# A change to a kernel

A Trainium2 kernel in raw Bass. Each change is traced through the code before it is run; then its result is given, and at the end why.

## The inputs

From the reference program:

~~~python
D_MODEL = 1024
BATCH = 1
SEQ = 2048
DEPTH = 2
DEC_BATCH = 8
DEC_SEQ = 4
PAST_LEN = 2048
PAGE_SIZE = 128
FOX_HEAD_DIM = 128
FOX_HEADS = D_MODEL // FOX_HEAD_DIM
FOX_WIDTH = FOX_HEADS * FOX_HEAD_DIM
Q_BLOCK = 128
N_MEM = 256
X_HEADS = 4
X_HEAD_DIM = 128
X_WIDTH = X_HEADS * X_HEAD_DIM
POOL_WINDOWS = (2, 4, 8, 16)
POOL_GROUPS = len(POOL_WINDOWS)
POOL_WIDTH = D_MODEL
POOL_GC = POOL_WIDTH // POOL_GROUPS
POOL_HIST = max(POOL_WINDOWS) - 1
BRANCH_WIDTH = FOX_WIDTH + X_WIDTH
FOX_IN = 3 * FOX_WIDTH + FOX_HEADS + X_WIDTH + BRANCH_WIDTH
POOL_IN = POOL_WIDTH + X_WIDTH + BRANCH_WIDTH
EPS = 1e-6
kernel_name = 'hybrid_fox_pool_memxattn_step'
_drawn_inputs = setup_inputs
def setup_inputs(seed: int = 0) -> dict:
    key = jax.random.key(seed)
    ks = jax.random.split(key, 20)
    f32 = jnp.float32
    n_pages = PAST_LEN // PAGE_SIZE
    n_used = DEC_BATCH * n_pages
    n_pool = n_used + (n_used + 3) // 4
    def nrm(k, shape, s=1.0):
        return s * jax.random.normal(k, shape, f32)
    page_table = jax.random.permutation(ks[9], n_pool)[:n_used].reshape(DEC_BATCH, n_pages).astype(jnp.int32)
    return {
        'x_prompt': nrm(ks[0], (BATCH, SEQ, D_MODEL)),
        'x_sample': nrm(ks[1], (DEC_BATCH, DEC_SEQ, D_MODEL)),
        'mem_prompt': nrm(ks[2], (BATCH, N_MEM, D_MODEL)),
        'cache_fox_k': nrm(ks[3], (n_pool, PAGE_SIZE, FOX_HEADS, FOX_HEAD_DIM)),
        'cache_fox_v': nrm(ks[4], (n_pool, PAGE_SIZE, FOX_HEADS, FOX_HEAD_DIM)),
        'cache_fox_logf': jax.nn.log_sigmoid(nrm(ks[5], (n_pool, PAGE_SIZE, FOX_HEADS)) + 4.0),
        'cache_mem_k': nrm(ks[6], (DEPTH, DEC_BATCH, N_MEM, X_HEADS, X_HEAD_DIM)),
        'cache_mem_v': nrm(ks[7], (DEPTH, DEC_BATCH, N_MEM, X_HEADS, X_HEAD_DIM)),
        'state_pool': nrm(ks[8], (DEC_BATCH, POOL_HIST, POOL_WIDTH)),
        'page_table': page_table,
        'norm_pre': 1.0 + nrm(ks[10], (DEPTH, D_MODEL), 0.1),
        'norm_post': 1.0 + nrm(ks[11], (DEPTH, D_MODEL), 0.1),
        'mem_norm': 1.0 + nrm(ks[12], (DEPTH, D_MODEL), 0.1),
        'w_mem_kv': nrm(ks[13], (DEPTH, D_MODEL, 2 * X_WIDTH), D_MODEL ** -0.5),
        'fox_w_in': nrm(ks[14], (D_MODEL, FOX_IN), D_MODEL ** -0.5),
        'fox_b_f': nrm(ks[15], (FOX_HEADS,), 0.01),
        'pool_w_in': nrm(ks[16], (D_MODEL, POOL_IN), D_MODEL ** -0.5),
        'pool_w_group': nrm(ks[17], (POOL_GROUPS, POOL_GC, POOL_GC), POOL_GC ** -0.5),
        'pool_scale': 1.0 + nrm(ks[18], (POOL_WIDTH,), 0.1),
        'w_out': nrm(ks[19], (DEPTH, BRANCH_WIDTH, D_MODEL), BRANCH_WIDTH ** -0.5),
    }
def setup_inputs(seed=0):
    import zlib
    import numpy as np
    out = dict(_drawn_inputs(seed))
    spreads = {}
    factors = {'fox_b_f': 21.467}
    for name, (base, spread) in spreads.items():
        noise = np.random.default_rng([zlib.crc32(name.encode()), seed]).standard_normal(out[name].shape)
        drawn = base * np.exp(spread * noise) if base else spread * noise
        out[name] = jnp.asarray(drawn.astype(out[name].dtype))
    for name, factor in factors.items():
        out[name] = (out[name] * factor).astype(out[name].dtype)
    return out
~~~

## The kernel

This version passes the check below. Parts that the changes do not touch are left out, as marked.

~~~python
from contextlib import ExitStack
import concourse.bass as bass
from concourse import mybir
from concourse.alu_op_type import AluOpType as ALU
F32 = mybir.dt.float32
F32R = mybir.dt.float32r
BF16 = mybir.dt.bfloat16
I32 = mybir.dt.int32
ACT = mybir.ActivationFunctionType
AX = mybir.AxisListType
ds = bass.ds
P = 128
D = 1024
KT = D // P
SEQ = 2048
NQ = SEQ // P
DB, TN = 8, 4
NS = DB * TN
# ... lines 19 to 21 left out
FH, XH, HD = 8, 4, 128
XW = XH * HD
BW = D + XW
NM = 256
PAGES = 16
# ... lines 27 to 29 left out
LOWEST = -3e38
# ... lines 31 to 33 left out
class Core:
# ... lines 35 to 41 left out
    def sb(self, name, shape, dt=F32):
        return self.room.enter_context(self.nc.sbuf_tensor(f"{name}_{self.tag}", shape, dt))
    def sem(self, name):
        free = self.nc.free_semaphores
        self.sems.append(self.nc.alloc_semaphore(f"{name}_{self.tag}", num=free[-1]))
        return self.sems[-1]
# ... lines 48 to 80 left out
    def when(self, tile):
        return lambda eng: self.landed(eng, tile)
# ... lines 83 to 86 left out
        for part in self.parts:
# ... lines 88 to 91 left out
        for part in self.parts:
# ... lines 93 to 103 left out
        at = self.chunks[ch][0]
        base = max(a for a in self.states if a <= at)
        return *self.states[base], at - base
def project_pass(nc, tag, const, banks, w, halves, columns, zT, bufs, rows, works, past_gates=None, left=None):
    N0, Q = len(columns), 4
    tiles = columns * 2
    NT = len(tiles)
# ... lines 111 to 125 left out
    sides, before, filled = [], [], [None, None]
# ... lines 127 to 132 left out
    with ExitStack() as s:
# ... lines 134 to 153 left out
        rows.landed = landed
        rows.last = [(z_out[t % 2], stored(t)) for t in (NT - 2, NT - 1)]
# ... lines 156 to 158 left out
        rows.tokens_landed = tokens_landed
# ... lines 160 to 178 left out
        def _(sp):
# ... lines 180 to 197 left out
            def store_tokens(n):
# ... lines 199 to 202 left out
                if width == P:
                    b = block0 + at // P
                    dst, src = prompt[b:b + count, :, head:head + 1, :].rearrange("n p o d -> p n (o d)"), tok[:, u, 0:count, :]
                else:
                    dst, src = sample.rearrange("b t h d -> (b t) h d")[:, head, :], tok[0:width, u, 0, :]
# ... lines 208 to 236 left out
        def _(pool):
            beside = Beside(works, "pool", pool)
            beside.advance(EARLY)
            if past_gates:
                pool.dma_start(ptab[:, :], page_table.rearrange("(o b) n -> o (b n)", o=1)).then_inc(pt_in, 16)
                pool.wait_ge(pt_in, 16)
                for b in range(DB):
                    with pool.Fori(0, PAGES) as n:
                        page = pool.value_load(ptab[0:1, ds(b * PAGES + n, 1)], min_val=0, max_val=logf_cache.shape[0] - 1)
# ... lines 246 to 325 left out
        def _(act):
            beside = Beside(works, "act", act)
            def evict(n):
                t, ch, part = jobs[n]
# ... lines 330 to 357 left out
def prompt_gates(nc, stack, room, const, bank, zT, f_row, bias_f, lf_prompt, cT, plan, ready, freed=()):
# ... lines 359 to 369 left out
    Z, ROUNDS = NQ // 2, 4
    ROUND0 = 8
    STEPS = ROUND0 + ROUNDS + 2
# ... lines 373 to 390 left out
        for sem, v in freed:
# ... lines 392 to 458 left out
    return Work(STEPS, plan, dict(sp=sp, pool=pool, pe=pe, act=act, dve=dve)), [(out_d, 32)]
# ... lines 460 to 464 left out
        self.base = nc.sbuf_usable_end // 32 * 32 - 4 * self.CC * 8
        spots = [self.base + 4 * self.CC * n for n in range(7, -1, -1)]
        def top(name, width, dt=F32):
# ... lines 468 to 504 left out
        return Work(3, plan, dict(sp=sp, act=act, dve=dve, pool=pool))
def fox_attention(nc, const, banks, zT, cT, bT, v_out, staging, output, chunk0, last_rows, cleared_late):
    ident, ones_r, mask = (const[n] for n in ("ident", "ones_r", "mask"))
    QB, NB, LAG, CK = 2, 3, 2, 4
# ... lines 509 to 513 left out
    S_BANKS, T_BANKS = banks[0:4], banks[4:6]
    OUT = [(banks[6 + n][:, 0:QW], banks[6 + n][:, QW:2 * QW]) for n in range(2)]
    with ExitStack() as s:
# ... lines 517 to 522 left out
        sc = c.sb("sc", [P, NB, SEQ])
        pT = c.sb("pT", [P, 2, NQ, QW])
        gate, mix = c.sb("gate", [P, 2, QW]), c.sb("mix", [P, 2, QW])
        mx, nm = c.sb("mx", [P, NB, 4]), c.sb("nm", [P, NB])
        rs, rr = c.sb("rs", [P, 2, QB]), c.sb("rr", [P, 2, QB])
# ... lines 528 to 541 left out
        s_done, s_used, nm_d, p_done = (c.sem(n) for n in ("scores_done", "scores_used", "maxima_ready", "exp_done"))
# ... lines 543 to 555 left out
        def splits(x):
            out = [(n, 0, ch) for ch, at in ((1, 1), (2, 3), (3, 6)) if x == at for n in range(2)]
            for n in range(2):
                for late in (0, 3):
                    h, rest = divmod(x - 4 - n - late, NQ)
# ... lines 561 to 563 left out
        def part(n, h, ch):
# ... lines 565 to 660 left out
        def _(pe):
            for x, qs, qt, product, _, _ in steps():
                n_parts = max(1, parts(qs, qt))
                for at in range(n_parts):
# ... lines 665 to 684 left out
                    if product is not None:
# ... lines 686 to 688 left out
                        late = 1 if half == 0 and n_parts > 1 else 0
# ... lines 690 to 719 left out
        def _(act):
# ... lines 721 to 729 left out
            for x, qs, qt, _, _, _ in steps():
# ... lines 731 to 740 left out
                if qs is not None:
# ... lines 742 to 745 left out
                    nc.scalar.activation(sc[:, qs % NB, 0:w], sc[:, qs % NB, 0:w], ACT.Exp, bias=nm[:, qs % NB:qs % NB + 1],
                                         accum_out=rs[:, J % 2, qs % QB:qs % QB + 1]).then_inc(p_done, 1)
# ... lines 748 to 752 left out
        def _(dve):
# ... lines 754 to 761 left out
            for x, qs, qt, _, jr, jm in steps():
# ... lines 763 to 785 left out
                for p in range(pieces[qs] if qs is not None else 0):
# ... lines 787 to 795 left out
                    nc.vector.tensor_tensor_reduce(out=sc[:, b, k0:k0 + w], in0=S_BANKS[g % 4][:, 0:w], in1=bias,
                                                   scale=1.0, scalar=LOWEST, op0=ALU.add, op1=ALU.max,
                                                   accum_out=mx[:, b, p:p + 1]).then_inc(s_used, 1)
# ... lines 799 to 811 left out
def memory_rows(nc, stack, room, tag, const, banks, mem, layers, plan):
    ident = const["ident"]
    NT = NM // P
    T_BANKS, O_BANKS = banks[0:2], banks[2:6]
# ... lines 816 to 830 left out
    STEPS = K0 + KT + 2
# ... lines 832 to 936 left out
    return Work(len(steps), plan, dict(sp=sp, pe=pe, act=act, dve=dve)), [(out, 16 * NT * len(layers)) for out in out_d]
def norm_rows(nc, stack, room, tag, const, banks, tiles, hold, gain, plan):
    ident = const["ident"]
    NT = len(tiles)
# ... lines 941 to 948 left out
    STEPS = NT + GAP + 2
# ... lines 950 to 956 left out
        _, rows, _, _, col, _ = tiles[t]
# ... lines 958 to 1028 left out
    return Work(STEPS, plan, dict(sp=sp, pe=pe, act=act, dve=dve)), lambda pe, n: pe.wait_ge(lo_d, 2 * n)
def memory_attention(nc, stack, room, tag, const, banks, zT, xq_row, gate_row, bT, k_mem, v_mem, plan, ready, freed=()):
    ident = const["ident"]
    NT = NM // P
    NCH, NU, NPAIR = NQ // 4, XH * NQ // 4, XH * NQ // 2
    S_BANKS, T_BANK, O_BANK = banks[0:2], banks[2], banks[3]
# ... lines 1035 to 1043 left out
    nm, rs, rr = (c.sb(n, [P, 2, 2]) for n in ("nm", "rs", "rr"))
    kv_in, kt_d, khi_d, klo_d = (c.sem(n) for n in ("kv_loaded", "k_transposed", "k_hi_done", "k_lo_done"))
# ... lines 1046 to 1048 left out
    s_done, nm_d, p_done, t_done, th_d, tl_d = (c.sem(n) for n in (
        "scores_done", "maxima_ready", "exp_done", "p_transposed", "pT_hi_done", "pT_lo_done"))
    rr_d, pn_d, o_done, mix_d = (c.sem(n) for n in ("row_inverse_ready", "p_normalised", "pv_done", "mix_ready"))
    LEAD, TAIL = 3, 7
    STEPS = LEAD + NPAIR + TAIL
    def at(U):
        half, rest = divmod(U, NU // 2)
# ... lines 1056 to 1063 left out
    def sp(sp):
        for i, pair, tr, u_q, u_g, u_o, u_m, u_s in steps():
# ... lines 1066 to 1077 left out
            if u_g is not None:
                U = u_g
# ... lines 1080 to 1152 left out
    def act(act):
        for i, pair, tr, u_q, u_g, u_o, u_m, u_s in steps():
# ... lines 1155 to 1169 left out
            if pair is not None:
                U = pair // 2
# ... lines 1172 to 1180 left out
    def dve(dve):
        for i, pair, tr, u_q, u_g, u_o, u_m, u_s in steps():
# ... lines 1183 to 1207 left out
            if u_m is not None:
                U = u_m
# ... lines 1210 to 1220 left out
    return Work(STEPS, plan, dict(sp=sp, pool=pool, pe=pe, act=act, dve=dve)), [(m, 16 * NU // 2) for m in mix_out]
def memory_sample(nc, stack, room, tag, const, banks, zT, q_row, gate_row, bT, k_mem, v_mem, plan, ready, freed=()):
    ident = const["ident"]
    CT, NT = 32, NM // P
    T_BANKS = banks[0:2]
    S_BANK, PT_BANK, O_BANK, X_BANK = ([b[:, 0:NM], b[:, NM:2 * NM]] for b in banks[2:6])
# ... lines 1227 to 1229 left out
    k_raw, v_raw = c.sb("k_raw", [P, 2, NT, XW]), c.sb("v_raw", [P, 2, NT, XW])
    kT = c.sb("kT", [P, 2, XH, NM])
    pb, pT = c.sb("pb", [P, 2, NM]), c.sb("pT", [P, 2, NT, P])
    o_sb = c.sb("o_sb", [P, 2, P])
    nm, rs, rr = (c.sb(n, [P, DB]) for n in ("nm", "rs", "rr"))
    zero_d, set_in, qx_d = (c.sem(n) for n in ("zeroed", "queries_loaded", "queries_placed"))
    k_in, v_in = ([c.sem(f"{n}{u}") for u in range(2)] for n in ("k_loaded", "v_loaded"))
    kt_d, ka_d, kv_d, s_done = (c.sem(n) for n in ("k_transposed", "kT_front_copied", "kT_back_copied", "scores_done"))
# ... lines 1238 to 1240 left out
    STEPS = DB + 6
    def batch(i, lag):
        b = i - 1 - lag
        return b if 0 <= b < DB else None
# ... lines 1245 to 1268 left out
        for sem, v in freed:
# ... lines 1270 to 1346 left out
    def dve(dve):
        for i in range(STEPS):
# ... lines 1349 to 1356 left out
            if b is not None:
                dve.wait_ge(kt_d, 2 * b + 2)
                if b >= 2:
                    dve.wait_ge(s_done, b - 1)
                nc.vector.tensor_copy(kT[:, b % 2, :, P:2 * P], T_BANKS[1][:, :].rearrange("p (h n) -> p h n", h=XH)).then_inc(kv_d, 1)
            b = batch(i, 3)
            if b is not None:
# ... lines 1364 to 1367 left out
                nc.vector.tensor_scalar(o_sb[:, b % 2, :], O_BANK[b % 2][:, 0:P], rr[:, b:b + 1], None, ALU.mult).then_inc(o_d, 1)
            b = batch(i, 1)
            if b is not None:
                dve.wait_ge(s_done, b + 1)
                nc.vector.tensor_reduce(nm[:, b:b + 1], S_BANK[b % 2], axis=AX.X, op=ALU.max, negate=True).then_inc(nm_d, 1)
            b = batch(i, 2)
            if b is not None:
                dve.wait_ge(p_d, b + 1)
                nc.vector.reciprocal(rr[:, b:b + 1], rs[:, b:b + 1]).then_inc(rr_d, 1)
            yield
    return Work(STEPS, plan, dict(sp=sp, pool=pool, pe=pe, act=act, dve=dve)), [(out_d, 16)]
class NextNorm:
    AT = (5, 8, 11)
    def __init__(self, const, states, gain, rows):
        self.ident, self.states, self.gain, self.rows = const["ident"], states, gain, rows
# ... lines 1383 to 1401 left out
    def act(self, act, t):
        nc, i = self.out.nc, self.tile(t, 1)
        if i is not None:
            act.wait_ge(self.x_in, 16 * (i + 1))
            act.wait_ge(self.out.yn_d, 2 * (t - 1) + 2)
            for j in range(2):
                nc.scalar.activation(self.bank(i, j)[:, :], self.x[:, i, j * 512:(j + 1) * 512], ACT.Square,
                                     accum_out=self.ss[:, i, j:j + 1]).then_inc(self.sq_d, 1)
# ... lines 1410 to 1417 left out
    def dve(self, dve, t):
        nc, i = self.out.nc, self.tile(t, 1)
        if i is not None:
            dve.wait_ge(self.sq_d, 2 * i + 2)
            nc.vector.tensor_tensor(self.st[:, i, 0:1], self.ss[:, i, 0:1], self.ss[:, i, 1:2], ALU.add).then_inc(self.ms_d, 1)
            dve.wait_ge(self.ms_d, 2 * i + 1)
            nc.vector.tensor_scalar(self.st[:, i, 1:2], self.st[:, i, 0:1], 1.0 / D, EPS, ALU.mult, ALU.add).then_inc(self.ms_d, 1)
# ... lines 1425 to 1450 left out
class Output:
# ... lines 1452 to 1547 left out
        return Work(6, plan, dict(sp=sp, act=act, dve=dve))
    def bank(self, t, half):
        return self.banks[2 * (t % 4) + half]
    def run(self, banks, following=None):
# ... lines 1552 to 1609 left out
        def _(act):
            for kind, n in self.order[len(self.early):]:
                self.high(act, kind, n)
            for t, (col, rows, _, _) in enumerate(tiles):
# ... lines 1614 to 1616 left out
                for half in range(2):
                    act.wait_ge(mm, 2 * t + half + 1)
                    nc.scalar.activation(y[0:rows, u, half * 512:(half + 1) * 512], bank(t, half)[0:rows, :], ACT.Square,
                                         accum_out=ss[0:rows, u, half:half + 1]).then_inc(sq_d, 1)
# ... lines 1621 to 1627 left out
        def _(dve):
# ... lines 1629 to 1631 left out
            for t, (col, rows, _, _) in enumerate(tiles):
                u = t % 2
                dve.wait_ge(sq_d, 2 * t + 2)
                nc.vector.tensor_tensor(st[0:rows, u, 0:1], ss[0:rows, u, 0:1], ss[0:rows, u, 1:2], ALU.add).then_inc(ms_d, 1)
                dve.wait_ge(ms_d, 2 * t + 1)
                nc.vector.tensor_scalar(st[0:rows, u, 1:2], st[0:rows, u, 0:1], 1.0 / D, EPS, ALU.mult, ALU.add).then_inc(ms_d, 1)
# ... lines 1638 to 1646 left out
                nc.vector.tensor_tensor(y[0:rows, u, :], y[0:rows, u, :], x[0:rows, u, :], ALU.add).then_inc(yx_d, 1)
# ... lines 1648 to 1651 left out
def sample_gates(nc, stack, room, const, banks, zT, f_row, bias_f, past, lf_sample, sufT, cnew, plan, ready, freed):
    ident, ones = const["ident"], const["ones"]
    T_BANKS, S_BANK, M_BANK = banks[0:2], banks[2], banks[5]
    c = Core(nc, stack, "sg", room)
    after = c.sb("after", [P, P])
# ... lines 1657 to 1666 left out
    STEPS = 14
# ... lines 1668 to 1686 left out
    def pool(pool):
        for sem, v in freed:
            pool.wait_ge(sem, v)
        nc.gpsimd.memset(after[:, :], 1.0).then_inc(tri, 1)
        nc.gpsimd.memset(past[:, :, PAGES:, :], 0.0).then_inc(zer, 1)
# ... lines 1692 to 1696 left out
    def act(act):
        for i in range(STEPS):
            if i == 1:
# ... lines 1700 to 1702 left out
                nc.scalar.activation(mag[:, :], mag[:, :], ACT.Exp, scale=-1.0).then_inc(act_d, 1)
# ... lines 1704 to 1710 left out
    def dve(dve):
        for i in range(STEPS):
            if i == 1:
                dve.wait_ge(f_in, 32)
                nc.vector.tensor_scalar(low[:, :], f[:, :], b_col[:, :], 0.0, ALU.add, ALU.min).then_inc(low_d, 1)
# ... lines 1716 to 1726 left out
            if 2 <= i < 8:
# ... lines 1728 to 1730 left out
                if n == 0:
                    nc.vector.tensor_copy(lfp[:, :, :].rearrange("p n (b h) -> p b n h", b=DB), past[:, :, 0:PAGES, :]).then_inc(scan_d, 1)
                elif n < 5:
                    src, dst, step = scans[(n - 1) % 2], scans[n % 2], 2 ** (n - 1)
                    nc.vector.tensor_add(dst[:, :, 0:PAGES, :], src[:, :, 0:PAGES, :], src[:, :, step:step + PAGES, :]).then_inc(scan_d, 1)
                else:
                    nc.vector.tensor_copy(ex[:, :, :].rearrange("p n (b h) -> p b n h", b=DB), past[:, :, 1:PAGES + 1, :]).then_inc(scan_d, 1)
            if i == 4:
                dve.wait_ge(lt_d, 1)
                nc.vector.tensor_copy(lf[:, :], M_BANK[0:NS, 0:FH]).then_inc(lc_d, 1)
            yield
    def pe(pe):
        for i in range(STEPS):
            if i == 3:
                pe.wait_ge(lf_d, 1)
                nc.tensor.transpose(M_BANK[0:NS, 0:FH], f[:, :], ident[0:FH, 0:FH]).then_inc(lt_d, 1)
# ... lines 1747 to 1756 left out
                    last = nc.tensor.matmul(out, ex[:, n, :], ones[:, :], start=False, stop=True)
                last.then_inc(suf_d, 1)
            yield
    return Work(STEPS, plan, dict(sp=sp, pool=pool, pe=pe, act=act, dve=dve)), [(out_d, 16 * (2 + TN))]
# ... lines 1761 to 1782 stand in the diff
    room_d, zero_d, mf_d, set_in, kn_in, new_in = (c.sem(n) for n in (
        "room_free", "zeroed", "mask_made", "queries_loaded", "k_new_loaded", "new_bias_loaded"))
    tab_in, tabv_in, bias_d, qx_d, new_d, newc_d = (c.sem(n) for n in (
# ... lines 1786 to 1816 stand in the diff
    def sp(sp):
        row = lambda r0: zT[r0:r0 + D, cols].rearrange("(h p) n -> p h n", p=P)
        for i in range(STEPS):
            s = i - LEAD
            if i == 0:
# ... lines 1822 to 1827 left out
                sp.dma_start(g_all[:, :, :], row(gate_row)).then_inc(set_in, 16)
                sp.dma_start(kn_raw[:, :, :], row(D)).then_inc(kn_in, 16)
                for n in range(Q):
                    sp.dma_start(q4[B * n:B * (n + 1), :, :], zT[0:D, cols].rearrange("(x k) n -> k x n", k=B)).then_inc(q4_in, 16)
# ... lines 1832 to 1838 stand in the diff
                sp.wait_ge(mf_d, 2)
                sp.wait_ge(zero_d, 5)
            if 0 <= s - 1 < FH:
# ... lines 1842 to 1848 stand in the diff
                for j in range(JT):
                    r0 = (b * FH + 2 * j) * TN
                    sp.dma_start(sc[CT * j:CT * j + 2 * TN, b % 2, 0:W], sufT[r0:r0 + 2 * TN, :]).then_inc(suf_in[b % 2], 16)
            if i == STEPS - 1:
# ... lines 1853 to 1856 left out
    def pool(pool):
        def load(y):
            b, p = divmod(y, NV)
            if y >= VR:
                pool.wait_ge(pv_d, y - VR + 1)
            if p == PAGES:
                pool.dma_start(v_raw[0:TN, y % VR, :], v_new[TN * b:TN * (b + 1), :]).then_inc(v_in[y % VR], 16)
            else:
                n = pool.value_load(ptab_v[0:1, b * PAGES + p:b * PAGES + p + 1], min_val=0, max_val=cache_v.shape[0] - 1)
                pool.dma_start(v_raw[:, y % VR, :], cache_v[ds(n, 1), :, :, :].rearrange("o t h d -> (o t) (h d)")).then_inc(v_in[y % VR], 16)
        for i in range(STEPS):
            s = i - LEAD
            if i == 0:
# ... lines 1870 to 1872 left out
                pool.wait_ge(mf_d, 1)
                nc.gpsimd.affine_select(out=maskf[:, :], in_=maskf[:, :], compare_op=ALU.is_ge, fill=NEG, base=0,
                                        pattern=[[-1, TN]], channel_multiplier=1).then_inc(mf_d, 1)
# ... lines 1876 to 1882 stand in the diff
                tokens_ready(pool)
                for y in range(VR):
                    load(y)
            for b, p in products(s):
                if NV * b + p + VR < DB * NV:
                    load(NV * b + p + VR)
            yield
    def pe(pe):
        for i in range(STEPS):
            s = i - LEAD
            if i == 2:
                pe.wait_ge(qx_d, 2)
                pe.wait_ge(kn_in, 16)
                for b in range(DB):
                    for g in range(2):
                        for j in range(JT):
                            h = 2 * j + g
# ... lines 1900 to 1906 stand in the diff
                for g in range(2):
                    last = nc.tensor.transpose(M_BANK[:, g * P:(g + 1) * P], o_sb[:, g * P:(g + 1) * P], ident[:, :])
                last.then_inc(x_d, 1)
            if turn(s) is not None:
# ... lines 1911 to 1916 left out
                    pe.wait_ge(newc_d, 1)
                if q == 2 and b:
                    pe.wait_ge(m_d, b)
# ... lines 1920 to 1940 stand in the diff
                if p == 0 and b:
                    pe.wait_ge(o_d, b)
                if p % 4 == 0:
                    pe.wait_ge(pth_d, NG * b + p // 4 + 1)
                pe.wait_ge(v_in[y % VR], 16 * (y // VR + 1))
                for j in range(JT):
                    last = nc.tensor.matmul(O_BANK[CT * j:CT * (j + 1), 0:2 * P], pT[:, p, CT * j:CT * (j + 1)],
                                            v_raw[:, y % VR, 2 * P * j:2 * P * (j + 1)], start=(p == 0), stop=(p == PAGES))
                last.then_inc(pv_d, 1)
            yield
    def act(act):
        for i in range(STEPS):
            s = i - LEAD
            if i == 1:
                act.wait_ge(set_in, 32)
                act.wait_ge(zero_d, 5)
                for g in range(2):
# ... lines 1958 to 1971 stand in the diff
                b, q = turn(s)
                n = min(4, NV - 4 * q)
                act.wait_ge(pt_d, NG * b + q + 1)
# ... lines 1975 to 1981 stand in the diff
                    act.wait_ge(rr_d, b - 1)
                nc.scalar.activation(sc[:, b % 2, 0:W + TN], sc[:, b % 2, 0:W + TN], ACT.Exp, bias=nm[:, b % 2:b % 2 + 1],
                                     accum_out=rs[:, b % 2:b % 2 + 1]).then_inc(p_d, 1)
            yield
    def dve(dve):
        for i in range(STEPS):
            s = i - LEAD
            if s == 12:
                dve.wait_ge(new_in, 16 * 2 * FH)
                nc.vector.tensor_tensor(c_bias[:, :, :], mask[:, :].unsqueeze(1).broadcast_to([P, DB, TN]), c_key[:, :, :], ALU.subtract).then_inc(bias_d, 1)
                dve.wait_ge(new_d, 1)
# ... lines 1993 to 2033 stand in the diff
                to = lambda t: t[:, :, TN * b:TN * (b + 1)].rearrange("p (j g) t -> p g j t", g=2)
                nc.vector.tensor_tensor(to(out_all), own, to(g_all), ALU.mult).then_inc(m_d, 1)
            yield
    return Work(STEPS, plan, dict(sp=sp, pool=pool, pe=pe, act=act, dve=dve)), [(out_d, 16)]
def pool_mixing(nc, stack, tag, const, banks, zT, state, w_group, scale, bT, state_prompt, state_sample, plan, first_ready, u_ready, gate_ready, freed):
    ident = const["ident"]
    G, CT, NC, CN, Z = 4, 2, 4, 512, 16
    EXT, TAIL = HIST + TN, HIST + NS
    Y_BANKS, T_BANKS, S_BANK = banks[0:2], banks[2:4], banks[4]
# ... lines 2043 to 2048 left out
    wg_raw = c.sb("wg_raw", [P, G, CT, CT * P])
    wg_hi, wg_lo = (c.sb(n, [P, G, CT, CT * P], F32R) for n in ("wg_hi", "wg_lo"))
# ... lines 2051 to 2054 left out
    ds_raw, g_s, mix_s = (c.sb(n, [P, KT, NS]) for n in ("ds_raw", "g_s", "mix_s"))
    ds_hi, ds_lo = (c.sb(n, [P, KT, NS], F32R) for n in ("ds_hi", "ds_lo"))
# ... lines 2057 to 2064 left out
    units = [(g, 2 * half + k) for half in range(2) for g in range(G) for k in range(2)]
    NU = len(units)
    levels = [g + 1 for g, _ in units]
    before = [sum(levels[:n]) for n in range(NU + 1)]
    fixed = [sum(1 for _, ch in units[:n] if ch == 0) for n in range(NU + 1)]
    LEAD, S0 = 4, 8
    STEPS = LEAD + NU + 3
    UW, GATE0 = slice(0, D), D + XW
    def unit(i, lag):
        n = i - LEAD - lag
        return n if 0 <= n < NU else None
    def sp(sp):
        for i in range(STEPS):
            if i == 0:
# ... lines 2079 to 2083 left out
                sp.dma_start(sc_col[:, :], scale.rearrange("(k p) -> p k", p=P), allow_slow_non_contiguous=True).then_inc(s_in, 16)
# ... lines 2085 to 2124 left out
    def pool(pool):
        for i in range(STEPS):
# ... lines 2127 to 2132 left out
            if n is not None:
# ... lines 2134 to 2141 left out
                for k in range(levels[n]):
# ... lines 2143 to 2147 left out
                    dst = acc[k % 2][:, 1, :]
                    nc.gpsimd.tensor_tensor(dst[:, lo:], src[:, lo:], src[:, lo - 2 ** k:Z + CN - 2 ** k], ALU.add).then_inc(sum_p, 1)
# ... lines 2150 to 2213 left out
    def dve(dve):
        n_ex = 0
        for i in range(STEPS):
# ... lines 2217 to 2231 left out
            if i == S0 + 3:
                src = ext
                for k in range(G):
                    if k:
                        dve.wait_ge(ex_d, n_ex)
                    sh, lo, dst = 2 ** k, 2 ** (k + 1) - 1, exa[k % 2]
                    for ct in range(KT):
                        if ct >= CT * (k + 1) or k == ct // CT:
                            nc.vector.tensor_tensor(dst[:, ct, :, lo:], src[:, ct, :, lo:], src[:, ct, :, lo - sh:EXT - sh], ALU.add).then_inc(ex_d, 1)
# ... lines 2241 to 2253 left out
            if n is not None:
# ... lines 2255 to 2260 left out
                for k in range(levels[n]):
# ... lines 2262 to 2264 left out
                    dst = acc[k % 2][:, 0, :]
                    nc.vector.tensor_tensor(dst[:, lo:], src[:, lo:], src[:, lo - 2 ** k:Z + CN - 2 ** k], ALU.add).then_inc(sum_v, 1)
# ... lines 2267 to 2283 left out
            if i == S0 + 7:
                dve.wait_ge(gs_in, 16)
                nc.vector.tensor_tensor(g_s[:, :, :], g_s[:, :, :], sc_col[:, :].unsqueeze(2).broadcast_to([P, KT, NS]), ALU.mult).then_inc(ms_d, 1)
                dve.wait_ge(ms_d, 1)
                dve.wait_ge(ys_d, 1)
                nc.vector.tensor_tensor(mix_s[:, :, :], g_s[:, :, :], S_BANK[:, 0:KT * NS].rearrange("p (k n) -> p k n", n=NS), ALU.mult).then_inc(ms_d, 1)
# ... lines 2290 to 2300 left out
    return Work(STEPS, plan, dict(sp=sp, pool=pool, pe=pe, act=act, dve=dve))
def decoder_step(nc, ins, outs):
# ... lines 2303 to 2317 left out
    with ExitStack() as s:
        banks = [s.enter_context(nc.psum_tensor(f"bank{i}", [P, 512], F32)) for i in range(8)]
# ... lines 2320 to 2331 left out
        def states(l, half, stack, begin=0):
            n = HALF + (0 if half else NS) - begin
            return [stack.enter_context(nc.sbuf_tensor(f"h{l}{half}{x}", [P, KT, n], F32R)) for x in ("hi", "lo")]
        def norms(l, stack, room, xp, xs, states0, states1, plan, freed=(), chunks=CHUNKS[0], begin=0):
            half = lambda n: [(xp[n * HALF + t * P:n * HALF + (t + 1) * P, :], P, *(states0, states1)[n], t * P - (0 if n else begin),
                               freed if n and not t else ()) for t in range(0 if n else begin // P, NQ // 2)]
            tiles = half(0) + [(xs, NS, *states0, HALF - begin, ())] + half(1)
# ... lines 2339 to 2344 left out
        def sample_memory(l, stack, room, z, q_row, gate_row, plan, ready, freed=()):
            def page(cache):
                return lambda b: cache[l][b].rearrange("t h d -> t (h d)")
            return memory_sample(nc, stack, room, f"sm{l}", const, banks[2:8], z, q_row, gate_row, bT,
                                 page(cache_mem_k), page(cache_mem_v), plan, ready, freed)
# ... lines 2350 to 2355 left out
        with ExitStack() as s0:
# ... lines 2357 to 2364 left out
            ptab = s0.enter_context(nc.sbuf_tensor("ptab_p0", [1, DB * PAGES], I32))
            def heads_out(half):
                parts = [(0, 4, P), (4 * P, 4, P)] + ([] if half else [(HALF, 1, NS)])
                block0 = half * NQ // 2
                return parts, dict(k=(block0, fox_k_p, fox_k_s), v=(block0, fox_v_p, fox_v_s))
            with ExitStack() as late_sems, ExitStack() as sems:
                with ExitStack() as room:
                    kv, ends = prompt_rows(sems, room, [(1.6, 0), (9, 15), (17, 30)])
                with ExitStack() as room:
                    sample, ends_s = sample_memory(0, sems, room, z0, 3 * D, 3 * D + XW + D, [(XQ + 1.7, 0), (28, 14)],
                                                   rows.when(XQ - 1), ends)
                later = states(0, 1, s0)
                with ExitStack() as held:
                    past = held.enter_context(nc.sbuf_tensor("past", [P, DB, PAGES + PAGES // 2, FH], F32))
# ... lines 2379 to 2381 left out
                                                         [(EARLY, 1), (EARLY / 2, 3), (0, 5), (0.6, 8), (1.2, 11), (28, 11), (NT - 1, 21)], ends_s)
                    with ExitStack() as room:
                        gates, ends_g = sample_gates(nc, late_sems, room, const, banks[2:8], z0, F_ROW, fox_b_f, past, fox_lf_s, sufT,
                                                     cnew, [(NT + 0.5, 0), (NT + 2.3, 14)], rows.when(XQ), rows.first_done)
# ... lines 2386 to 2392 stand in the diff
                    late, ends_l = prompt_gates(nc, sems, room, const, banks[7], z0, F_ROW, fox_b_f, fox_lf_p, cT, [(NT + 35.3, 0), (NT + 40, 14)],
                                        rows.when(NT + XQ), ends_f)
                    head = chunk0.work([(NT + 39.9, 0), (NT + 40, 1), (NT + 40.95, 3)], lambda eng: (rows.landed(eng, NT - KT), rows.tokens_landed(eng)), ends_l)
                halves = [Half({0: first}, CHUNKS[0], STORES[0], normed, heads_out(0), STRIPS[0]),
                          Half({0: later}, CHUNKS[1], STORES[1], all_normed, heads_out(1), STRIPS[1])]
                project_pass(nc, "p0", const, banks, fox_w_in, halves, tiles, z0, bufs, rows,
                             [making, norm, kv, sample, gates, fox, prompt, late, head], (page_table, cache_logf, past, ptab), left)
# ... lines 2400 to 2410 left out
        NT = len(tiles)
        with ExitStack() as s1:
# ... lines 2413 to 2418 left out
            with ExitStack() as room:
                sample, ends_s = sample_memory(1, s1, room, z1, D, D + XW + D, [(NT + 0.5, 0), (NT + 5, 14)], rows.when(2 * XH - 1), rows.first_done)
                prompt, ends_p = prompt_memory(1, s1, room, z1, D, D + XW + D, [(NT + 5, 0), (NT + 9, 15), (NT + 14.5, 42)],
                                               rows.when(NT + 2 * XH - 1), ends_s)
            mixing = pool_mixing(nc, s1, "pm", const, banks[2:8], z1, state_pool, pool_w_group, pool_scale, bT,
                                 pool_p.rearrange("a n d -> (a n) d"), pool_s,
                                 [(NT + 14.5, 0), (NT + 18.7, 12), (NT + 20.7, 14), (NT + 22.7, 16), (NT + 23.95, 17)],
                                 rows.when(NT - 1), rows.when(NT + 2 * KT - 1), lambda sp, g: rows.landed(sp, NT + 2 * KT + 2 * g + 1), ends_p)
# ... lines 2427 to 2449 left out
~~~

## The check

Each version is built for the chip and then run in the instruction-level simulator with its race detector on. The run must end, and the outputs must be finite and agree with the reference within bounds. A version can fail by a data race, a semaphore race, a deadlock, NaN or inf, wrong values, a read of memory that it has not written, or a refusal by the build. The simulator fills memory that was never written with NaN and refuses most reads of bytes that still belong to an earlier tile. The race detector takes semaphore waits and drains, with what follows from them, as order. Queue order serves between TensorE's matmuls and transposes, except in the row-tile case below; on another engine it does not order a compute instruction's write after an earlier compute instruction's read, whatever the distance. It also counts as data races, when nothing orders them, two engines on one PSUM bank and 32-partition quadrant, reads included; two matmuls from different row tiles of one tiling mode into one bank and quadrant; and two Pool instructions in which different Q7 cores both read or both write the same 16 partitions, the cores being counted from each operand's start partition. A wait on an engine's compute instruction covers its earlier compute instructions. Most reads of SBUF or PSUM bytes last written under another tensor's name are refused, padding included.

## Change 1, to the kernel above

~~~diff
--- before.py
+++ after.py
@@ -1761,22 +1761,22 @@
 def sample_fox(nc, stack, room, const, banks, zT, gate_row, bT, cache_k, cache_v, page_table, sufT, cnew, v_new, plan, ready, tokens_ready, freed):
     ident = const["ident"]
     JT, CT, NV = 4, 32, PAGES + 1
-    KR, VR, Q, B = 3, 4, 4, 32
+    KR, VR, Q, B, GP = 4, 4, 4, 32, 8
     W = PAGES * P
     NG = (NV + 3) // 4
     S_BANKS, O_BANK, M_BANK = banks[0:4], banks[4], banks[5]
     c = Core(nc, stack, "sf", room)
     g_all, out_all = (c.sb(n, [P, FH, NS]) for n in ("gate", "out_all"))
-    q4, qx4 = c.sb("q4", [P, FH * Q, NS]), c.sb("qx4", [P, 2, FH, Q, CT])
+    q4, qx4 = c.sb("q4", [P, FH * Q, NS]), c.sb("qx4", [P, FH, Q, CT])
     k_raw, v_raw = c.sb("k_raw", [P, KR, D]), c.sb("v_raw", [P, VR, D])
-    kT = c.sb("kT", [P, 2, Q, FH, Q, B])
-    start = kT[:, 1, :, :, :, :].rearrange("p y h x k -> p (y h x k)")
+    kT = c.sb("kT", [P, 2, GP, JT, Q, B])
+    start = kT[:, 1, :, :, :, :].rearrange("p n j x k -> p (n j x k)")
     qx = start[:, 0:DB * FH * CT].rearrange("p (b h r) -> p b h r", b=DB, h=FH)
     q_raw, kn_raw = (start[:, DB * FH * CT + n * FH * NS:DB * FH * CT + (n + 1) * FH * NS].rearrange("p (h n) -> p h n", h=FH) for n in range(2))
     sc = c.sb("sc", [P, 2, NV * P])
     pT = c.sb("pT", [P, NV, P])
     o_sb = c.sb("o_sb", [P, 2 * P])
-    mx, nm, rs, rr = c.sb("mx", [P, 2, PAGES + 1]), c.sb("nm", [P, 2]), c.sb("rs", [P, 2]), c.sb("rr", [P, 2])
+    mx, nm, rs, rr = c.sb("mx", [P, 2, PAGES // GP * Q + 1]), c.sb("nm", [P, 2]), c.sb("rs", [P, 2]), c.sb("rr", [P, 2])
     snew, c_key, c_bias = (c.sb(n, [P, DB, TN]) for n in ("snew", "c_key", "c_bias"))
     mask, maskf = c.sb("mask", [P, TN]), c.sb("maskf", [TN, TN])
     ptab, ptab_v = (c.sb(n, [1, DB * PAGES], I32) for n in ("ptab", "ptab_v"))
@@ -1786,31 +1786,38 @@
         "table_loaded", "table_v_loaded", "new_bias_ready", "queries_placed", "new_scores_done", "new_scores_copied"))
     k_in, v_in = ([c.sem(f"{n}{u}") for u in range(m)] for n, m in (("k_loaded", KR), ("v_loaded", VR)))
     suf_in = [c.sem(f"suffix_loaded{u}") for u in range(2)]
-    kt_d, q4_in, q4_d, s_done, sc_d = (c.sem(n) for n in ("k_transposed", "queries_spread", "queries_split", "scores_done", "scores_biased"))
+    kt_d = [c.sem(f"k_transposed{g}") for g in range(2)]
+    q4_in, q4_d, s_done, sc_d = (c.sem(n) for n in ("queries_spread", "queries_split", "scores_done", "scores_biased"))
     nm_d, p_d, rr_d = (c.sem(n) for n in ("maximum_ready", "exp_done", "inverse_ready"))
     pt_d, pth_d = c.sem("p_transposed"), c.sem("pT_copied")
     pv_d, o_d, x_d, m_d, out_d = (c.sem(n) for n in ("pv_done", "o_scaled", "o_transposed", "mixed", "stored"))
     cols = slice(SEQ, TOK)
     NPG = DB * PAGES
     LEAD = 3
-    STEPS = LEAD + PAGES * DB + 23
+    STEPS = LEAD + PAGES * DB + 24
     def rows(h):
         return slice(CT * (h // 2) + TN * (h % 2), CT * (h // 2) + TN * (h % 2 + 1))
     def batch(s, at):
         b, rest = divmod(s - at, PAGES)
         return b if rest == 0 and 0 <= b < DB else None
-    def quad(s):
-        g = s // Q - 1
-        return divmod(g, PAGES // Q) if s % Q == 0 and 0 <= g < DB * PAGES // Q else None
+    def scores(s):
+        G, g = divmod(s - GP, GP)
+        return (G, g) if g < 2 and 0 <= G < NPG // GP else None
+    def turns(s):
+        if not 0 <= s <= NPG:
+            return []
+        late = [(s - 1, 1)] if s % GP == 1 and s > 1 else []
+        now = [(s, 0)] + ([(s, 1)] if s % GP or s == 0 else []) if s < NPG else []
+        return late + now
     def turn(s):
         for b in range(DB):
-            q, rest = divmod(s - PAGES * b - 19, 2)
+            q, rest = divmod(s - PAGES * b - 20, 2)
             if rest == 0 and 0 <= q < NG:
                 return b, q
         return None
     def products(s):
         for b in range(DB):
-            y = s - PAGES * b - 19
+            y = s - PAGES * b - 20
             if 0 <= y < PAGES and y % 2:
                 return [(b, y - 1), (b, y)] + ([(b, PAGES)] if y == PAGES - 1 else [])
         return []
@@ -1832,7 +1839,7 @@
                 sp.wait_ge(tab_in, 16)
             for x in ([i] if i < KR else [s + KR - 1] if 1 <= s < NPG - KR + 1 else []):
                 if x >= KR:
-                    sp.wait_ge(kt_d, x - KR + 1)
+                    sp.wait_ge(kt_d[1], x - KR + 1)
                 n = sp.value_load(ptab[0:1, x:x + 1], min_val=0, max_val=cache_k.shape[0] - 1)
                 sp.dma_start(k_raw[:, x % KR, :], cache_k[ds(n, 1), :, :, :].rearrange("o t h d -> (o t) (h d)")).then_inc(k_in[x % KR], 16)
             if i == 1:
@@ -1842,7 +1849,7 @@
                 h = s - 1
                 sp.dma_start(mask[rows(h), :], maskf[:, :]).then_inc(new_in, 16)
                 sp.dma_start(c_key[rows(h), :, :].rearrange("q b t -> q (b t)"), cnew[h, :].partition_broadcast(TN)).then_inc(new_in, 16)
-            b = 0 if i == 1 else batch(s, -5)
+            b = 0 if i == 1 else batch(s, -4)
             if b is not None and (b or i == 1):
                 if b >= 2:
                     sp.wait_ge(pt_d, NG * (b - 1))
@@ -1876,7 +1883,7 @@
                 nc.gpsimd.memset(mask[:, :], 0.0).then_inc(zero_d, 1)
                 nc.gpsimd.memset(c_key[:, :, :], 0.0).then_inc(zero_d, 1)
                 nc.gpsimd.memset(qx, 0.0).then_inc(zero_d, 1)
-                nc.gpsimd.memset(qx4[:, :, :, :, :], 0.0).then_inc(zero_d, 1)
+                nc.gpsimd.memset(qx4[:, :, :, :], 0.0).then_inc(zero_d, 1)
                 nc.gpsimd.memset(sc[:, :, :], 0.0).then_inc(zero_d, 1)
                 pool.wait_ge(tabv_in, 16)
             if s == 10:
@@ -1900,7 +1907,7 @@
                             last = nc.tensor.matmul(M_BANK[CT * j:CT * (j + 1), TN * b:TN * (b + 1)], qx[:, b, h, :],
                                                     kn_raw[:, h, TN * b:TN * (b + 1)], start=(g == 0), stop=(g == 1))
                 last.then_inc(new_d, 1)
-            b = batch(s, 38)
+            b = batch(s, 39)
             if b is not None:
                 pe.wait_ge(o_d, b + 1)
                 pe.wait_ge(pth_d, min(NG * (b + 1) + 2, NG * DB))
@@ -1920,21 +1927,19 @@
                 for n in range(min(4, NV - 4 * q)):
                     last = nc.tensor.transpose(M_BANK[:, n * P:(n + 1) * P], sc[:, b % 2, (4 * q + n) * P:(4 * q + n + 1) * P], ident[:, :])
                 last.then_inc(pt_d, 1)
-            if quad(s) is not None:
-                b, n = quad(s)
-                G = PAGES // Q * b + n
-                pe.wait_ge(kt_d, Q * (G + 1))
+            if scores(s) is not None:
+                G, g = scores(s)
+                b = G * GP // PAGES
+                pe.wait_ge(kt_d[g], GP * (G + 1))
                 pe.wait_ge(q4_d, 2 * (b + 1))
-                if G:
+                if G and g == 0:
                     pe.wait_ge(sc_d, Q * G)
-                for m in range(2 * Q):
-                    g, x = divmod(m, Q)
+                for x in range(Q):
                     for y in range(Q):
                         at = slice(B * y, B * (y + 1))
                         for j in range(JT):
-                            h = 2 * j + g
-                            last = nc.tensor.matmul(S_BANKS[y][CT * j:CT * (j + 1), 0:P], qx4[at, b % 2, h, x, :], kT[at, G % 2, :, h, x, :],
-                                                    start=(m == 0), stop=(m == 2 * Q - 1))
+                            last = nc.tensor.matmul(S_BANKS[y][CT * j:CT * (j + 1), 0:GP * B], qx4[at, 2 * j + g, x, :],
+                                                    kT[at, g, :, j, x, :], start=(g == 0 and x == 0), stop=(g == 1 and x == Q - 1))
                 last.then_inc(s_done, 1)
             for b, p in products(s):
                 y = NV * b + p
@@ -1958,14 +1963,14 @@
                     nc.scalar.activation(qx[:, :, :, :].rearrange("p b (j g) r -> p g j b r", g=2)[:, g, :, :, TN * g:TN * (g + 1)],
                                          q_raw[:, :, :].rearrange("p (j g) (b t) -> p g j b t", g=2, t=TN)[:, g, :, :, :],
                                          ACT.Copy, scale=SCALE).then_inc(qx_d, 1)
-            for b in ([0, 1] if i == 1 else [batch(s, -13)]):
-                if b is not None and (b >= 2 or i == 1):
+            for b in ([0] if i == 1 else [batch(s, 2)]):
+                if b is not None and (b or i == 1):
                     if b == 0:
                         act.wait_ge(q4_in, 16 * Q)
-                    if b >= 2:
-                        act.wait_ge(s_done, PAGES // Q * (b - 1))
+                    if b:
+                        act.wait_ge(s_done, 2 * b * (PAGES // GP))
                     for g in range(2):
-                        nc.scalar.activation(qx4[:, b % 2, :, :, :].rearrange("p (j g) x r -> p g j x r", g=2)[:, g, :, :, TN * g:TN * (g + 1)],
+                        nc.scalar.activation(qx4[:, :, :, :].rearrange("p (j g) x r -> p g j x r", g=2)[:, g, :, :, TN * g:TN * (g + 1)],
                                              q4[:, :, :].rearrange("p (j g x) n -> p g j x n", g=2, x=Q)[:, g, :, :, TN * b:TN * (b + 1)],
                                              ACT.Copy, scale=SCALE).then_inc(q4_d, 1)
             if turn(s) is not None:
@@ -1975,7 +1980,7 @@
                 if b:
                     act.wait_ge(pv_d, NV * (b - 1) + 4 * q + n)
                 nc.scalar.copy(pT[:, 4 * q:4 * q + n, :], M_BANK[:, 0:n * P].rearrange("p (n r) -> p n r", r=P)).then_inc(pth_d, 1)
-            b = batch(s, 17)
+            b = batch(s, 18)
             if b is not None:
                 act.wait_ge(nm_d, b + 1)
                 if b >= 2:
@@ -1993,41 +1998,45 @@
                 nc.vector.tensor_copy(snew[:, :, :], M_BANK[:, 0:DB * TN].rearrange("p (b t) -> p b t", t=TN)).then_inc(newc_d, 1)
                 dve.wait_ge(bias_d, 1)
                 dve.wait_ge(newc_d, 1)
-            if 0 <= s < NPG:
-                G = s // Q
-                dve.wait_ge(k_in[s % KR], 16 * (s // KR + 1))
-                if s % Q == 0 and G:
-                    dve.wait_ge(new_d if G == 1 else s_done, 1 if G == 1 else G - 1)
-                nc.vector.transpose(kT[:, G % 2, s % Q, :, :, :].rearrange("p h x k -> p (h x k)"), k_raw[:, s % KR, :]).then_inc(kt_d, 1)
-            if quad(s) is not None:
-                b, n = quad(s)
-                G = PAGES // Q * b + n
-                dve.wait_ge(s_done, G + 1)
+            for page, g in turns(s):
+                G = page // GP
+                if g == 0:
+                    dve.wait_ge(k_in[page % KR], 16 * (page // KR + 1))
+                if page == 0 and g == 1:
+                    dve.wait_ge(new_d, 1)
+                elif page % GP == 0 and G:
+                    dve.wait_ge(s_done, 2 * G - 1 + g)
+                nc.vector.transpose(kT[:, g, page % GP, :, :, :].rearrange("p j x k -> p j (x k)"),
+                                    k_raw[:, page % KR, :].rearrange("p (j g d) -> p g j d", g=2, d=P)[:, g, :, :]).then_inc(kt_d[g], 1)
+            if scores(s) is not None and scores(s)[1] == 1:
+                G = scores(s)[0]
+                b, n = divmod(G, PAGES // GP)
+                dve.wait_ge(s_done, 2 * (G + 1))
                 if n == 0:
                     dve.wait_ge(suf_in[b % 2], 16 * JT * (b // 2 + 1))
-                part = sc[:, b % 2, n * Q * P:(n + 1) * Q * P].rearrange("p (x y k) -> p y x k", x=Q, y=Q)
+                part = sc[:, b % 2, n * GP * P:(n + 1) * GP * P].rearrange("p (n y k) -> p y n k", y=Q, k=B)
                 for y in range(Q):
                     dst = part[:, y, :, :]
-                    nc.vector.tensor_tensor_reduce(out=dst, in0=S_BANKS[y][:, 0:P].rearrange("p (x k) -> p x k", x=Q), in1=dst, scale=1.0,
+                    nc.vector.tensor_tensor_reduce(out=dst, in0=S_BANKS[y][:, 0:GP * B].rearrange("p (n k) -> p n k", k=B), in1=dst, scale=1.0,
                                                    scalar=LOWEST, op0=ALU.add, op1=ALU.max, accum_out=mx[:, b % 2, Q * n + y:Q * n + y + 1]).then_inc(sc_d, 1)
-                if n == PAGES // Q - 1:
+                if n == PAGES // GP - 1:
                     nc.vector.tensor_tensor_reduce(out=sc[:, b % 2, W:W + TN], in0=snew[:, b, :], in1=c_bias[:, b, :], scale=1.0, scalar=LOWEST,
-                                                   op0=ALU.add, op1=ALU.max, accum_out=mx[:, b % 2, PAGES:PAGES + 1]).then_inc(bias_d, 1)
+                                                   op0=ALU.add, op1=ALU.max, accum_out=mx[:, b % 2, Q * (n + 1):Q * (n + 1) + 1]).then_inc(bias_d, 1)
                     dve.wait_ge(sc_d, Q * (G + 1))
                     dve.wait_ge(bias_d, b + 2)
                     nc.vector.tensor_reduce(nm[:, b % 2:b % 2 + 1], mx[:, b % 2, :], axis=AX.X, op=ALU.max, negate=True).then_inc(nm_d, 1)
-            b = batch(s, 18)
+            b = batch(s, 19)
             if b is not None:
                 dve.wait_ge(p_d, b + 1)
                 nc.vector.reciprocal(rr[:, b % 2:b % 2 + 1], rs[:, b % 2:b % 2 + 1]).then_inc(rr_d, 1)
-            b = batch(s, 35)
+            b = batch(s, 36)
             if b is not None:
                 dve.wait_ge(pv_d, NV * (b + 1))
                 dve.wait_ge(rr_d, b + 1)
                 if b:
                     dve.wait_ge(x_d, b)
                 nc.vector.tensor_scalar(o_sb[:, :], O_BANK[:, 0:2 * P], rr[:, b % 2:b % 2 + 1], None, ALU.mult).then_inc(o_d, 1)
-            b = batch(s, 38)
+            b = batch(s, 39)
             if b is not None:
                 dve.wait_ge(x_d, b + 1)
                 own = M_BANK[:, 0:2 * (P + TN)].rearrange("p (g x) -> p g x", x=P + TN)[:, :, 0:P].rearrange("p g (j r) -> p g j r", r=CT)[:, :, :, 0:TN]
@@ -2386,7 +2395,7 @@
                 with ExitStack() as room:
                     fox, ends_f = sample_fox(nc, late_sems, room, const, banks[2:8], z0, 3 * D + XW, bT, cache_k, cache_v, page_table,
                                              sufT, cnew, fox_v_s.rearrange("b t h d -> (b t) (h d)"),
-                                             [(NT + 2.3, 0), (NT + 4, 3), (NT + 35, 154)], rows.when(NT - 1),
+                                             [(NT + 2.3, 0), (NT + 4, 3), (NT + 35, 155)], rows.when(NT - 1),
                                              lambda eng: rows.tokens_landed(eng), ends_g)
                 with ExitStack() as room:
                     prompt, _ = prompt_memory(0, sems, room, z0, 3 * D, 3 * D + XW + D, [(NT + 35, 0), (NT + 35.1, 1), (NT + 35.5, 1), (NT + 41, 42)], rows.when(NT + XQ - 1), ends_f)
~~~

### Trace

1. Hunks in order.
- Constants and buffers: KR 3→4, new GP=8; qx4 loses its double buffer; kT becomes [P,2(g),8(n),4(j),4(x),32]; `start` is re-flattened; mx has 9 columns per half.
- Semaphores: kt_d becomes a pair; k_in has one more; STEPS is LEAD+128+24.
- Schedules: quad becomes scores and turns; turn and products move 19→20.
- SP: K reload waits kt_d[1]; suffix load moves -5→-4.
- Pool: memset of the 4-D qx4.
- PE: output transpose 38→39; scores run in two halves per group of 8 pages, 256 columns.
- ACT: qx4 refill at batch(s,2); Exp 17→18.
- DVE: two transposes per page; score reduction over [y,n,k]; later steps shifted by one.
- Plan count 154→155.

2. Sizes. kT is 2·8·4·4·32 = 8192 floats, as before. `start` holds 4096 floats; qx takes 2048, q_raw and kn_raw 256 each, so 2560 fit. qx4 falls from 8 KiB to 4 KiB, k_raw grows from 12 KiB to 16 KiB, mx falls from 136 to 72 bytes. Memory does not grow, and no space sum is needed. Semaphores grow by two; the free pool's total is in left-out lines.

3. Do turns() cover every half page once? s=0: (0,0),(0,1). s=1: late is excluded by `s > 1`; now gives (1,0),(1,1). s=8: (8,0) only. s=9: (8,1),(9,0),(9,1). s=120: (120,0); s=121 gives (120,1) and page 121. s=127: both halves. s=128: nothing. Each half receives its 128 pages in order.

4. Do the transpose contents match the matmul? Input is `k_raw` viewed as [P,4,128] with step 256; output is [P,4,128] contiguous. In 32×32 blocks, partition 32y+i, column (j,x,k) holds token 32y+k, head 2j+g, dim 32x+i. The stationary `qx4[at, 2 * j + g, x, :]` gives dim 32x+i on row i of the same quadrant y. The sum over g and x lands at S_BANKS[y], quadrant j, column (n,k). The zero columns of qx4 keep the two g heads in separate rows. Both 32-column block rows lie inside one j, so no block straddles the step. The VectorE page gives 32×32 blocks as the unit; it does not say whether a three-dimensional pattern is refused. Some doubt remains there.

5. Start flags and banks. `start=(g == 0 and x == 0)` is the first matmul of each (y,j), which is its own bank × quadrant. The group stays open from s=8G+8 to 8G+9; the other PE work visible in these two steps goes to M_BANK and O_BANK, other banks. The Trainium skill's PSUM page makes first_mm clear only its bank and written quadrants, so the open sums survive. Row tile y always has its own bank. Output is 256 fp32 columns, 1 KiB.

6. Can kT be overwritten while scores read it? Page 8 g=0 waits s_done ≥ 2·1-1+0 = 1, which is scores (0,0). (8,1) waits 2, scores (0,1). Page 120: G=15, waits 29 and 30; s_done after (14,0) is 29 and after (14,1) is 30. The other pages of the group follow these waits on the DVE. Closed.

7. Does page 0, g=1 destroy qx, q_raw or kn_raw early? `if page == 0 and g == 1: dve.wait_ge(new_d, 1)`. new_d comes from the last matmul at PE i=2, after qx_d ≥ 2 and kn_in. qx_d covers ACT's reads of q_raw and follows the memset. All readers of `start` are ordered. DVE i=3 waits on PE i=2, with no return wait visible.

8. K ring. SP loads x=0..3 at i=0..3, then s=1 gives x=4 and s=124 gives x=127. x=4 waits kt_d[1] ≥ 1: page 0's second half. Its first half was issued earlier on the DVE, and the check lets that wait cover earlier instructions. x=12 at s=9 waits kt_d[1] ≥ 9, i.e. (8,1), issued at s=9. The DVE there needs pages 8 and 9, loaded at s=5 and 6. The late half needs no new k_in wait, since (8,0) already waited. No cycle.

9. Single qx4. Refill b=1 at s=18 waits s_done ≥ 4; G=1 g=1 runs at s=17 and brings 4. PE G=2 at s=24 waits q4_d ≥ 4. b=7: s=114, wait 28; G=13 g=1 at s=113 brings 28. G=14 at s=120. b=0 at s=2 is skipped by `b or i == 1`. The nonzero columns are the same for every batch, so the rest stays zero.

10. Score banks. (G,0) waits sc_d ≥ 4G, all four DVE reads of the previous group, done at s=8G+1. DVE reads after s_done ≥ 2(G+1). No PE/DVE overlap on S_BANKS is left. Order in sc: n·1024 + page·128 + 32y + k, token order as V needs.

11. mx columns: 0..3, 4..7, and 8 from `Q * (n + 1)` with n=1. All nine are written before nm, under sc_d ≥ Q(G+1) and bias_d ≥ b+2. c_bias is made at s=12, the first use at s=17. Does rewriting mx at b race with the reduction of b-2? The suffix wait for b traces back through pt_d, the Exp and nm_d, so the read is ordered.

12. Suffix reload for b at s=16b-4 waits pt_d ≥ NG(b-1). The last transposes of b-2 run at 16(b-2)+28 = 16b-4, the same step; DVE needs the result at 16b+9. No visible wait in that PE step depends on this DMA.

13. Tail per batch: reduction 16b+17, Exp +18, reciprocal +19, turns +20..28, products +21..35, scale +36, output transpose +39. The next batch's q=0 and q=1 fall at +36 and +38, q=2 at +40 with m_d. The transpose at +39 waits pth_d for q=1, and q=2 waits m_d ≥ b+1: M_BANK is handed over in order. p=0 of the next batch at +37 waits o_d. Last: b=7, s=151, i=154 = STEPS-1. Plan ends at 155.

14. Deadlock in a busy step: s=24. PE does turn q=2 of b=0, then scores (2,0), needing sc_d ≥ 8 from DVE s=17. DVE's (24,0) waits for (2,0), s_done 5. For b≥1, q=2 also waits m_d from the step before. Forward only.

15. Weighing. No wait was found short, and no value wrong. The riskiest new access is the page-0 odd-half transpose over `start`, closed by `dve.wait_ge(new_d, 1)`; next is the single qx4, closed by s_done ≥ 4b. What remains is the unseen semaphore total and the three-dimensional transpose operand. The forecast is a pass.

Verdict before the run: it passes the check (chance of passing: 83 in 100).

### Result

The version passed the check. It also gave the right result on a Trainium2 chip.

## Why change 1 passed

A near version was refused by the build:

~~~text
AssertionError: ran out of SBUF while allocating tensor pT_sf (dt.float32[128, 17, 128]); need 8704B, have 8288B (base=221056, top=229344)
  line 2456, in kernel: decoder_step(nc, ins, outs)
  line 2396, in decoder_step: fox, ends_f = sample_fox(nc, late_sems, room, const, banks[2:8], z0, 3 * D + XW, bT, cache_k, cache_v, page_table,
  line 1777, in sample_fox: pT = c.sb("pT", [P, NV, P])
  line 43, in sb: return self.room.enter_context(self.nc.sbuf_tensor(f"{name}_{self.tag}", shape, dt))
~~~

From that version to this one (the hunks that bear on the fault; 2 others are left out):

~~~diff
--- before.py
+++ after.py
@@ -1768,5 +1768,5 @@
     c = Core(nc, stack, "sf", room)
     g_all, out_all = (c.sb(n, [P, FH, NS]) for n in ("gate", "out_all"))
-    q4, qx4 = c.sb("q4", [P, FH * Q, NS]), c.sb("qx4", [P, 2, FH, Q, CT])
+    q4, qx4 = c.sb("q4", [P, FH * Q, NS]), c.sb("qx4", [P, FH, Q, CT])
     k_raw, v_raw = c.sb("k_raw", [P, KR, D]), c.sb("v_raw", [P, VR, D])
     kT = c.sb("kT", [P, 2, GP, JT, Q, B])
@@ -1939,5 +1939,5 @@
                         at = slice(B * y, B * (y + 1))
                         for j in range(JT):
-                            last = nc.tensor.matmul(S_BANKS[y][CT * j:CT * (j + 1), 0:GP * B], qx4[at, b % 2, 2 * j + g, x, :],
+                            last = nc.tensor.matmul(S_BANKS[y][CT * j:CT * (j + 1), 0:GP * B], qx4[at, 2 * j + g, x, :],
                                                     kT[at, g, :, j, x, :], start=(g == 0 and x == 0), stop=(g == 1 and x == Q - 1))
                 last.then_inc(s_done, 1)
@@ -1964,12 +1964,12 @@
                                          q_raw[:, :, :].rearrange("p (j g) (b t) -> p g j b t", g=2, t=TN)[:, g, :, :, :],
                                          ACT.Copy, scale=SCALE).then_inc(qx_d, 1)
-            for b in ([0, 1] if i == 1 else [batch(s, -13)]):
-                if b is not None and (b >= 2 or i == 1):
+            for b in ([0] if i == 1 else [batch(s, 2)]):
+                if b is not None and (b or i == 1):
                     if b == 0:
                         act.wait_ge(q4_in, 16 * Q)
-                    if b >= 2:
-                        act.wait_ge(s_done, PAGES // Q * (b - 1))
+                    if b:
+                        act.wait_ge(s_done, 2 * b * (PAGES // GP))
                     for g in range(2):
-                        nc.scalar.activation(qx4[:, b % 2, :, :, :].rearrange("p (j g) x r -> p g j x r", g=2)[:, g, :, :, TN * g:TN * (g + 1)],
+                        nc.scalar.activation(qx4[:, :, :, :].rearrange("p (j g) x r -> p g j x r", g=2)[:, g, :, :, TN * g:TN * (g + 1)],
                                              q4[:, :, :].rearrange("p (j g x) n -> p g j x n", g=2, x=Q)[:, g, :, :, TN * b:TN * (b + 1)],
                                              ACT.Copy, scale=SCALE).then_inc(q4_d, 1)
~~~

The easiest place to break was SBUF space. `KR` going from 3 to 4 adds one 1024-float page to `k_raw`, 4096 bytes per partition. `kT` stays at 8192 floats, so nothing there pays for it.

The payment is `qx4 = c.sb(... [P, FH, Q, CT])`, 4096 bytes instead of 8192. The near version kept `[P, 2, FH, Q, CT]`, and the build refused `pT_sf`: 8704 bytes needed, 8288 left, 416 short. With the 4096 bytes back, 12384 are left and `pT` fits with 3680 over. The buffers after it total 2560 bytes before padding. The limit comes from the message, the sizes from the code.

One buffer must then be refilled between batches. ACT does so at `batch(s, 2)` after `act.wait_ge(s_done, 2 * b * (PAGES // GP))`, which is 4b: both halves of the two groups of every earlier batch. For b=1 that count comes from the scores at s=17, the refill is at s=18, and the next scores at s=24 wait `q4_d` for 4. Both directions are closed. The near run shows only the space side; dropping either wait is not run.

The trace in hindsight. The forecast was right. Step 2 decided the space question: `qx4` gives back exactly what `k_raw` takes. Step 9 decided the price of it, with the waits of 4 for b=1 and 28 for b=7. The result settles the two doubts of step 15: the build found enough semaphores and accepted the three-dimensional transpose operands, and the chip run gave the right result with them. The semaphore total had rested on left-out lines. Step 15 ranked the page-0 transpose over `start` as riskiest; the near run shows that space was tight as well.

To carry over. When a change deepens one SBUF ring and pays by halving another double buffer, add up the bytes of both, then check that the refill waits for the last reader of the previous contents and that the next reader waits for the refill.
